# A change to a kernel

A Trainium2 kernel in Tile for eight cores. Each change is traced through the code before it is run; then its result is given, and at the end why.

## The inputs

From the reference program:

~~~python
D_MODEL = 2048
BATCH = 1
SEQ = 256
DEPTH = 1
HEAD_DIM = 128
A_Q_HEADS = 8
A_KV_HEADS = 2
A_REP = A_Q_HEADS // A_KV_HEADS
WINDOW = 128
BLOCK = 128
B_HEADS = 4
D_FF = 5632
ROPE_THETA = 10000.0
EPS = 1e-6
NEG_INF = -1e30
A_Q = A_Q_HEADS * HEAD_DIM
A_KV = A_KV_HEADS * HEAD_DIM
A_WIDTH = A_Q
B_QK = B_HEADS * 2 * HEAD_DIM
B_V = B_HEADS * 2 * HEAD_DIM
B_WIDTH = B_V
GATE_W = 2 * D_MODEL
W_IN_COLS = A_Q + 2 * A_KV + 2 * B_QK + B_V + GATE_W
SPLITS = tuple(np.cumsum([A_Q, A_KV, A_KV, B_QK, B_QK, B_V, D_MODEL])[:].tolist())
kernel_name = "hybrid_gated_window_gqa_diff_attn_macaron"
_drawn_inputs = setup_float32
def setup_float32(seed: int = 0) -> dict:
    key = jax.random.key(0)
    ks = jax.random.split(key, 24)
    L = DEPTH
    def nrm(k, shape, fan_in):
        return jax.random.normal(k, shape, jnp.float32) * (fan_in ** -0.5)
    def gain(k, dim):
        return 1.0 + 0.05 * jax.random.normal(k, (L, dim), jnp.float32)
    return {
        "x": jax.random.normal(ks[0], (BATCH, SEQ, D_MODEL), jnp.float32),
        "ffn1_pre_g": gain(ks[1], D_MODEL),
        "ffn1_w_gate": nrm(ks[2], (L, D_MODEL, D_FF), D_MODEL),
        "ffn1_w_up": nrm(ks[3], (L, D_MODEL, D_FF), D_MODEL),
        "ffn1_w_down": nrm(ks[4], (L, D_FF, D_MODEL), D_FF),
        "ffn1_post_g": gain(ks[5], D_MODEL),
        "mix_pre_g": gain(ks[6], D_MODEL),
        "w_in": nrm(ks[7], (L, D_MODEL, W_IN_COLS), D_MODEL),
        "gate_bias": 0.01 * jax.random.normal(ks[8], (L, GATE_W), jnp.float32),
        "sink_logit": 0.5 * jax.random.normal(ks[9], (L, A_Q_HEADS), jnp.float32),
        "lambda_q1": 0.1 * jax.random.normal(ks[10], (L, HEAD_DIM), jnp.float32),
        "lambda_k1": 0.1 * jax.random.normal(ks[11], (L, HEAD_DIM), jnp.float32),
        "lambda_q2": 0.1 * jax.random.normal(ks[12], (L, HEAD_DIM), jnp.float32),
        "lambda_k2": 0.1 * jax.random.normal(ks[13], (L, HEAD_DIM), jnp.float32),
        "subln_g": gain(ks[14], 2 * HEAD_DIM),
        "w_proj_a": nrm(ks[15], (L, A_WIDTH, D_MODEL), A_WIDTH),
        "w_proj_b": nrm(ks[16], (L, B_WIDTH, D_MODEL), B_WIDTH),
        "w_out": nrm(ks[17], (L, D_MODEL, D_MODEL), D_MODEL),
        "mix_post_g": gain(ks[18], D_MODEL),
        "ffn2_pre_g": gain(ks[19], D_MODEL),
        "ffn2_w_gate": nrm(ks[20], (L, D_MODEL, D_FF), D_MODEL),
        "ffn2_w_up": nrm(ks[21], (L, D_MODEL, D_FF), D_MODEL),
        "ffn2_w_down": nrm(ks[22], (L, D_FF, D_MODEL), D_FF),
        "ffn2_post_g": gain(ks[23], D_MODEL),
    }
def setup_float32(seed=0):
    import zlib
    import numpy as np
    out = dict(_drawn_inputs(seed))
    spreads = {}
    factors = {'gate_bias': 8.0, 'sink_logit': 8.0, 'ffn2_post_g': 3.646}
    for name, (base, spread) in spreads.items():
        noise = np.random.default_rng([zlib.crc32(name.encode()), seed]).standard_normal(out[name].shape)
        drawn = base * np.exp(spread * noise) if base else spread * noise
        out[name] = __import__('jax').numpy.asarray(drawn.astype(out[name].dtype))
    for name, factor in factors.items():
        out[name] = (out[name] * factor).astype(out[name].dtype)
    return out
def setup_inputs():
    return {k: jnp.asarray(v).astype(jnp.bfloat16) for k, v in setup_float32(0).items()}
~~~

## The kernel

This version passes the check below. Parts that the changes do not touch are left out, as marked.

~~~python
import math
import ml_dtypes
import numpy as np
from concourse import bass, mybir
BF = mybir.dt.bfloat16
F32 = mybir.dt.float32
I32 = mybir.dt.int32
ACTF = mybir.ActivationFunctionType
OP = mybir.AluOpType
AX = mybir.AxisListType
GROUPS = [list(range(8))]
D = 2048
EPS = 1e-6
SCALE = 128.0**-0.5
LAM_INIT = 0.8 - 0.6 * math.exp(0.0)
def input_shard_spec():
    ax = ("core_a", "core_b", "hbm")
    spec = {}
    for n in ("ffn1", "ffn2"):
        spec[n + "_w_gate"] = (None, None, ax)
        spec[n + "_w_up"] = (None, None, ax)
        spec[n + "_w_down"] = (None, ax, None)
    spec["w_proj_a"] = (None, None, ax)
    spec["w_proj_b"] = (None, None, ax)
    spec["w_out"] = (None, ax, None)
# ... lines 26 to 32 stand in the diff
    q, k = i[:, None], i[None, :]
    m = np.zeros((128, 2, 256), np.float32)
# ... lines 35 to 60 stand in the diff
        def big(shape=(128, 512), dt=F32):
# ... lines 62 to 78 stand in the diff
        )
        nc.gpsimd.dma_start(
            out=rows[98:100, :], in_=gb[0, bass.ds(pid * 256 + D, 256)].rearrange("(a p) -> a p", p=128)
        )
# ... lines 83 to 167 stand in the diff
        def gain(i):
            return gcol[:, i * 16 : (i + 1) * 16].unsqueeze(2).to_broadcast([128, 16, 16])
        xT = wp.tile([128, 16, 256], BF, tag="xTwq", name="xT")
# ... lines 171 to 179 stand in the diff
                for X in range(2):
                    c0 = (4 * j + kk) * 128
                    nc.tensor.transpose(
                        tp[:, kk, X * 128 : (X + 1) * 128], xs[:, X, c0 : c0 + 128], ident
                    )
            if j % 2 == 0:
# ... lines 186 to 203 stand in the diff
                    accum_out=sst[:, X, j : j + 1],
# ... lines 205 to 214 stand in the diff
            nc.tensor.matmul(
                rbp[:, X * 128 : (X + 1) * 128], lhsT=rx[:], rhs=identf, start=(X == 0), stop=(X == 1),
                skip_group_check=True,
# ... lines 218 to 223 stand in the diff
        for X in range(2):
            nc.vector.tensor_copy(out=xres[X][:], in_=xop[:, :, X * 16 : (X + 1) * 16])
        hT = [ap.tile([128, 256], BF, name=f"hT{i}") for i in range(6)]
# ... lines 227 to 231 left out
        def up_weight(grp, bank, g, kb):
            j, kk = kb // 4, kb % 4
# ... lines 234 to 238 left out
        def silu(bank_ps, i, c0, n, rbs):
            p0, p1 = (0, 1) if i < 5 else (0, 0)
            np_ = 128 if i < 5 else 64
            us = slice(0, 128) if i < 5 else slice(64, 128)
            gs = slice(0, np_)
            gate, upv = bank_ps[gs, p0, :], bank_ps[us, p1, :]
            if rbs is not None:
                zg = rp.tile([128, 256], BF, tag="zg", name="zg")
                zu = rp.tile([128, 256], BF, tag="zu", name="zu")
                nc.vector.tensor_tensor(out=zg[gs, 0:n], in0=gate, in1=rbs[gs, :], op=OP.mult)
                nc.vector.tensor_tensor(out=zu[gs, 0:n], in0=upv, in1=rbs[us, :], op=OP.mult)
                gate, upv = zg[gs, 0:n], zu[gs, 0:n]
            elif i == 5:
                zu = rp.tile([128, 256], BF, tag="zu", name="zu")
# ... lines 253 to 259 stand in the diff
            )
            nc.vector.tensor_tensor(out=hT[i][gs, c0 : c0 + n], in0=ww[gs, 0:n], in1=upv, op=OP.mult)
        def ffn_up(rhs_of, c0, n, rbs):
            for grp in range(2):
                blocks = up_blocks(grp)
                banks = [big((128, 2, n)) for _ in range(3)]
                for kb in range(16):
                    for bank, g, i in blocks:
                        nc.tensor.matmul(
                            banks[bank][:, g, :],
                            lhsT=up_weight(grp, bank, g, kb),
                            rhs=rhs_of(kb),
                            start=(kb == 0 and g == 0),
                            stop=(kb == 15 and (g == 1 or i == 5)),
                            skip_group_check=True,
                        )
# ... lines 276 to 292 stand in the diff
            ps = [big() for _ in range(4)]
            for k in range(kfirst):
                for n in range(4):
                    nc.tensor.matmul(ps[n][:], lhsT=lhs_of(k), rhs=rhs_of(k, n), start=(k == 0), stop=False)
# ... lines 297 to 305 left out
        def down(X, fsb):
            mm_rows(
# ... lines 308 to 311 left out
                fsb,
                3 if X == 0 else 0,
            )
        def a2a(cc, recv, fsb, sem, piece):
            cs = slice(piece * 1024, (piece + 1) * 1024)
# ... lines 317 to 383 stand in the diff
            def relayout(dst, src):
                for j in range(4):
                    nc.vector.tensor_copy(
# ... lines 387 to 481 stand in the diff
            nc.vector.tensor_reduce(out=sm[:, 0:2], in_=sc, axis=AX.X, op=OP.max)
            nc.vector.tensor_scalar(
                out=sm[:, 2:4], in0=sm[:, 0:2], scalar1=sink[:, 0:1], scalar2=-1.0, op0=OP.max, op1=OP.mult
# ... lines 485 to 503 left out
            for k in range(2):
                for q in range(2):
                    nc.tensor.transpose(
                        tA[:, k, q * 128 : (q + 1) * 128], pA[:, q, k * 128 : (k + 1) * 128], ident
                    )
            pAT = scr2[:, 512:1024].rearrange("p (a b) -> p a b", a=2)
            nc.vector.tensor_copy(out=pAT, in_=tA[:])
# ... lines 511 to 522 stand in the diff
            nc.tensor.matmul(lps[:], lhsT=onesf[:], rhs=lp[:, 0:2], start=True, stop=True)
            nc.scalar.activation(out=lp[:, 2:4], in_=lps[:], func=ACTF.Exp)
            nc.vector.scalar_tensor_tensor(
                out=lp[:, 4:5], in0=lp[:, 2:3], scalar=LAM_INIT, in1=lp[:, 3:4], op0=OP.add, op1=OP.subtract
            )
# ... lines 528 to 534 stand in the diff
            nc.vector.tensor_reduce(out=sb[:, 0:2], in_=sB[:], axis=AX.X, op=OP.max)
            nc.vector.tensor_scalar(
                out=sb[:, 2:4], in0=sb[:, 0:2], scalar1=-SCALE, scalar2=None, op0=OP.mult
# ... lines 538 to 546 left out
            t1 = scr2[:, 1536:2048].bitcast(F32)
# ... lines 548 to 554 left out
            tB = small([128, 2, 128], BF)
            for k in range(2):
                nc.tensor.transpose(tB[:, k, :], pB[:, k * 128 : (k + 1) * 128], ident)
            pBT = scr2[:, 2304:2560].rearrange("p (a b) -> p a b", a=2)
            nc.vector.tensor_copy(out=pBT, in_=tB[:])
# ... lines 560 to 570 stand in the diff
            )
            tO = small([128, 2, 128], BF)
            oBs = ap.tile([128, 2, 128], BF, name="oBs")
            for m in range(2):
                nc.tensor.transpose(tO[:, m, :], oBn[:, m * 128 : (m + 1) * 128], ident)
                nc.vector.tensor_scalar(
# ... lines 577 to 583 stand in the diff
                out=hb[:], in0=gcol[:, 96:100], scalar1=0.5, scalar2=None, op0=OP.mult
            )
            for c in range(4):
                gp = big((128, 256))
                for kb in range(16):
                    nc.tensor.matmul(
                        gp[:], lhsT=wgt[:, kb, c * 128 : (c + 1) * 128],
# ... lines 591 to 598 stand in the diff
            mT = ap.tile([128, 2, 256], BF, name="mT")
            pA_ps = big((128, 2, 256))
            for c in range(2):
                for k in range(8):
                    nc.tensor.matmul(
                        pA_ps[:, c, :], lhsT=wpa[:, k, c * 128 : (c + 1) * 128], rhs=oaa[:, k, :],
# ... lines 605 to 610 left out
            for X in range(2):
# ... lines 612 to 620 left out
                nc.vector.scalar_tensor_tensor(
                    out=uB[:, :, ts_], in0=tg[:, 2:4, ts_], scalar=1.0, in1=pB_ps[:], op0=OP.add, op1=OP.mult
                )
# ... lines 624 to 630 stand in the diff
        recv2 = [shared(f"sh_kv{X}", [128, D]) for X in range(2)]
        yall = [shared(t, [128, 8, 256]) for t in ("sh_oa", "sh_ob")]
        with tc.collective(
            replica_groups=GROUPS,
            shared_outs=[recv[0][:], recv[1][:], hall2[:], recv2[0][:], recv2[1][:], yall[0][:], yall[1][:]],
            sems=12,
        ) as cc:
            s = cc.sems
# ... lines 639 to 645 left out
                )
            wout(0, fsb[0])
            a2a(cc, recv[0], fsb[0], s[0], 0)
# ... lines 649 to 663 stand in the diff
            a2a(cc, recv2[0], fsb[0], s[7], 1)
# ... lines 665 to 671 stand in the diff
                ty = small([128, 2, 128], BF)
                for j in range(2):
                    nc.tensor.transpose(ty[:, j, :], yb[:, j, :, :].rearrange("p t k -> p (t k)"), ident)
# ... lines 675 to 685 left out
~~~

## The check

Each version is built for the chip and then run in the instruction-level simulator with its race detector on. The run must end, and the outputs must be finite and agree with the reference within bounds. A version can fail by a data race, a semaphore race, a deadlock, NaN or inf, wrong values, a read of memory that it has not written, or a refusal by the build. The simulator fills memory that was never written with NaN and refuses most reads of bytes that still belong to an earlier tile. Tile gives a tile its slot at its first write; tiles of one tag take their slots in the order in which the code first writes them, while other ready work may be reordered; a deadlock over slots is found when the kernel is built.

## Change 1, to the kernel above

~~~diff
--- before.py
+++ after.py
@@ -26,7 +26,7 @@
     spec["sink_logit"] = (None, ax)
     return spec
 def _bf16_table():
-    t = np.zeros((128, 128 + 16 + 512), np.float32)
+    t = np.zeros((128, 128 + 16 + 512 + 384), np.float32)
     t[:, 0:128] = np.eye(128)
     t[:, 128:144] = (np.arange(128)[:, None] % 16) == np.arange(16)[None, :]
     i = np.arange(128)
@@ -35,26 +35,31 @@
     m[:, 0, 128:256] = np.where(k <= q, 0.0, -1e30)
     m[:, 1, 0:128] = np.where(k >= q, 0.0, -1e30)
     t[:, 144:656] = m.reshape(128, 512)
+    t[:, 656:1040] = _rope_table()
     return t.astype(ml_dtypes.bfloat16)
-def _f32_table():
+def _rope_table():
     pos = np.arange(256, dtype=np.float32)
     inv = (10000.0 ** (-np.arange(0, 128, 2, dtype=np.float32) / 128)).astype(np.float32)
     ang = pos[:, None] * inv[None, :]
-    cs = np.stack([np.cos(ang), np.sin(ang), -np.sin(ang)], 1)
-    cs = cs.reshape(2, 128, 3, 64).transpose(1, 0, 2, 3)
-    return np.ascontiguousarray(
-        np.concatenate([cs.reshape(128, 384), np.eye(128)], 1).astype(np.float32)
-    )
+    cs = np.stack([np.cos(ang), -np.sin(ang), np.sin(ang)], 1)
+    return cs.reshape(2, 128, 3, 64).transpose(1, 0, 2, 3).reshape(128, 384)
 def kernel(tc, ins, outs):
     nc = tc.nc
     out = outs[0]
     pid = nc.partition_id()
     bft = nc.inline_tensor(_bf16_table(), name="bft")
-    f32t = nc.inline_tensor(_f32_table(), name="f32t")
+    f32t = nc.inline_tensor(np.eye(128, dtype=np.float32), name="f32t")
+    def after(one, other, sync=False):
+        cls = mybir.DependencyClass.Sync if sync else mybir.DependencyClass.NoSync
+        tc.add_manual_dep(
+            one.ins, other.ins.name, mybir.DependencyInfo(cls, mybir.DependencyReason.DATA), reason="order"
+        )
+        return one
     with (
         tc.sbuf_pool(name="w", bufs=1) as wp,
         tc.sbuf_pool(name="act", bufs=1) as ap,
         tc.sbuf_pool(name="rot", bufs=2) as rp,
+        tc.sbuf_pool(name="one", bufs=1) as rq,
         tc.psum_pool(name="big", bufs=6) as pb,
         tc.psum_pool(name="small", bufs=2) as psm,
     ):
@@ -62,17 +67,27 @@
             return pb.tile(list(shape), dt, tag="big", name="big")
         def small(shape, dt=F32):
             return psm.tile(list(shape), dt, tag="small", name="small")
-        bfc = ap.tile([128, 656], BF, name="bfc")
-        nc.scalar.dma_start(out=bfc[:], in_=bft[:, :])
+        bfc = ap.tile([128, 144], BF, name="bfc")
+        nc.scalar.dma_start(out=bfc[:], in_=bft[:, 0:144])
         ident = bfc[:, 0:128]
         sel = bfc[:, 128:144]
-        mask = bfc[:, 144:656]
+        rows1 = ap.tile([16, 128], BF, name="rows1")
+        nc.scalar.dma_start(out=rows1[:], in_=ins["ffn1_pre_g"][0].rearrange("(a p) -> a p", p=128))
+        xo = ap.tile([128, D], BF, tag="fsb1", name="xo")[0:32, :]
+        for X in range(2):
+            nc.gpsimd.dma_start(
+                out=xo[X * 16 : (X + 1) * 16, :], in_=ins["x"][0, bass.ds(pid * 16 + X * 128, 16), :]
+            )
+        identf_t = ap.tile([128, 128], F32, name="identf")
+        nc.gpsimd.dma_start(out=identf_t[:], in_=f32t[:, :])
+        identf = identf_t[:]
         rows = ap.tile([106, 128], BF, name="rows")
-        vecs = ["ffn1_pre_g", "ffn1_post_g", "mix_pre_g", "mix_post_g", "ffn2_pre_g", "ffn2_post_g"]
+        vecs = ["ffn1_post_g", "mix_pre_g", "mix_post_g", "ffn2_pre_g", "ffn2_post_g"]
         for i, v in enumerate(vecs):
             nc.gpsimd.dma_start(
-                out=rows[i * 16 : (i + 1) * 16, :], in_=ins[v][0].rearrange("(a p) -> a p", p=128)
-            )
+                out=rows[(i + 1) * 16 : (i + 2) * 16, :], in_=ins[v][0].rearrange("(a p) -> a p", p=128)
+            )
+        nc.gpsimd.dma_start(out=rows[0:16, :], in_=ins["ffn1_pre_g"][0].rearrange("(a p) -> a p", p=128))
         gb = ins["gate_bias"]
         nc.gpsimd.dma_start(
             out=rows[96:98, :], in_=gb[0, bass.ds(pid * 256, 256)].rearrange("(a p) -> a p", p=128)
@@ -83,85 +98,91 @@
         nc.gpsimd.dma_start(out=rows[100:102, :], in_=ins["subln_g"][0].rearrange("(a p) -> a p", p=128))
         for i, v in enumerate(["lambda_q1", "lambda_q2", "lambda_k1", "lambda_k2"]):
             nc.gpsimd.dma_start(out=rows[102 + i : 103 + i, :], in_=ins[v][0:1, :])
-        xo = ap.tile([128, D], BF, tag="fsb1", name="xo")[0:32, :]
-        for X in range(2):
-            nc.gpsimd.dma_start(
-                out=xo[X * 16 : (X + 1) * 16, :], in_=ins["x"][0, bass.ds(pid * 16 + X * 128, 16), :]
-            )
         sink = ap.tile([128, 1], BF, name="sink")
         nc.gpsimd.dma_start(out=sink[:], in_=ins["sink_logit"][0:1, 0:1].to_broadcast([128, 1]))
-        f32c = ap.tile([128, 512], F32, name="f32c")
-        nc.gpsimd.dma_start(out=f32c[:], in_=f32t[:, :])
-        rope = f32c[:, 0:384].rearrange("p (x c d) -> p x c d", x=2, c=3)
-        identf = f32c[:, 384:512]
+        mrt = ap.tile([128, 896], BF, name="mrt")
+        nc.gpsimd.dma_start(out=mrt[:], in_=bft[:, 144:1040])
+        mask = mrt[:, 0:512].rearrange("p (a b) -> p a b", a=2)
+        rope = mrt[:, 512:896].rearrange("p (x c d) -> p x c d", x=2, c=3)
         xs = wp.tile([128, 2, D], BF, tag="xwo", name="xs")
         wg1, wu1, w2 = {}, {}, {}
-        def load_up(n):
+        def up_loads(n):
             def view(w):
                 return ins[n + w][0].rearrange("(kb p) c -> p kb c", p=128)
             vg, vu = view("_w_gate"), view("_w_up")
+            todo = []
             for j in range(4):
                 ks = slice(4 * j, 4 * j + 4)
                 wg1[j] = wp.tile([128, 4, 384], BF, tag=f"wg1_{j}", name=f"wg1_{j}")
                 wu1[j] = wp.tile([128, 4, 384], BF, tag=f"wu1_{j}", name=f"wu1_{j}")
                 if n == "ffn1":
-                    nc.sync.dma_start(
-                        out=xs[:, :, j * 512 : (j + 1) * 512],
-                        in_=ins["x"][0, :, j * 512 : (j + 1) * 512].rearrange("(x p) c -> p x c", p=128),
-                    )
-                nc.sync.dma_start(out=wg1[j][:], in_=vg[:, ks, 0:384])
-                nc.sync.dma_start(out=wu1[j][:], in_=vu[:, ks, 0:384])
+                    todo.append(
+                        (
+                            xs[:, :, j * 512 : (j + 1) * 512],
+                            ins["x"][0, :, j * 512 : (j + 1) * 512].rearrange("(x p) c -> p x c", p=128),
+                        )
+                    )
+                todo.append((wg1[j][:], vg[:, ks, 0:384]))
+                todo.append((wu1[j][:], vu[:, ks, 0:384]))
             for j in range(4):
                 ks = slice(4 * j, 4 * j + 4)
                 w2[j] = wp.tile([128, 4, 704], BF, tag=f"w2_{j}", name=f"w2_{j}")
-                nc.sync.dma_start(out=w2[j][:, :, 0:320], in_=vg[:, ks, 384:704])
-                nc.sync.dma_start(out=w2[j][:, :, 384:704], in_=vu[:, ks, 384:704])
+                todo.append((w2[j][:, :, 0:320], vg[:, ks, 384:704]))
+                todo.append((w2[j][:, :, 384:704], vu[:, ks, 384:704]))
+            return todo
+        def up_tails():
+            for j in range(4):
                 nc.gpsimd.tensor_copy(out=w2[j][:, :, 320:384], in_=w2[j][:, :, 640:704])
         wd = {}
-        def load_down(n):
+        def down_loads(n):
+            todo = []
             for j in range(3):
                 wd[j] = wp.tile([128, 2, D], BF, tag=f"wd{j}", name=f"wd{j}")
                 for i in range(2):
                     k = 2 * j + i
-                    if k == 5:
-                        nc.gpsimd.memset(wd[j][64:128, i, :], 0.0)
-                        nc.sync.dma_start(out=wd[j][0:64, i, :], in_=ins[n + "_w_down"][0, 640:704, :])
-                    else:
-                        nc.sync.dma_start(
-                            out=wd[j][:, i, :], in_=ins[n + "_w_down"][0, k * 128 : (k + 1) * 128, :]
-                        )
-        load_up("ffn1")
-        load_down("ffn1")
+                    np_ = 64 if k == 5 else 128
+                    todo.append((wd[j][0:np_, i, :], ins[n + "_w_down"][0, k * 128 : k * 128 + np_, :]))
+            nc.gpsimd.memset(wd[2][64:128, 1, :], 0.0)
+            return todo
+        def load(todo, n=None, trig=None):
+            for dst, src in todo[:n]:
+                d = nc.sync.dma_start(out=dst, in_=src)
+                if trig is not None:
+                    after(d, trig, sync=True)
+            if n is not None:
+                del todo[:n]
+        load(up_loads("ffn1"))
+        up_tails()
+        load(down_loads("ffn1"))
         wi = ins["w_in"]
-        def wcols(start, n):
-            return wi[0, :, bass.ds(start, n)].rearrange("(kb p) c -> p kb c", p=128)
+        def wcols(start, n, k0=0, k1=16):
+            return wi[0, k0 * 128 : k1 * 128, bass.ds(start, n)].rearrange("(kb p) c -> p kb c", p=128)
         wqkv = wp.tile([128, 16, 448], BF, name="wqkv")
-        nc.sync.dma_start(out=wqkv[:, :, 0:128], in_=wcols(pid * 128, 128))
-        nc.sync.dma_start(out=wqkv[:, :, 128:256], in_=wcols(pid * 128 + 2560, 128))
-        nc.sync.dma_start(out=wqkv[:, :, 256:384], in_=wcols(pid * 128 + 3584, 128))
-        nc.sync.dma_start(out=wqkv[:, :, 384:448], in_=wcols(pid * 64 + 1024, 64))
+        wqkv_loads = []
+        for k0 in (0, 8):
+            ks = slice(k0, k0 + 8)
+            wqkv_loads.append((wqkv[:, ks, 0:192], wcols(pid * 192, 192, k0, k0 + 8)))
+            wqkv_loads.append((wqkv[:, ks, 192:448], wcols(pid * 256 + 2560, 256, k0, k0 + 8)))
+        load(wqkv_loads, 3)
         ones = ap.tile([128, 128], BF, name="ones")
         nc.vector.memset(ones[:], 1.0)
         onesf = ap.tile([128, 128], F32, name="onesf")
         nc.vector.memset(onesf[:], 1.0)
-        def rsqrt(dst, src, n, scale, eps, parts=128):
+        mhalf = ap.tile([128, 1], F32, name="mhalf")
+        nc.vector.memset(mhalf[:], -0.5)
+        epst = ap.tile([128, 1], F32, name="epst")
+        nc.vector.memset(epst[:], EPS)
+        act_state = {}
+        def act_tables(name, last):
+            act_state["set"] = after(nc.scalar.preload_act_table_set(name), last)
+        def rsqrt(dst, src, n, scale, parts=128):
             v = rp.tile([128, 16], F32, tag="nr_v", name="nr_v")[0:parts, 0:n]
-            i = rp.tile([128, 16], I32, tag="nr_i", name="nr_i")[0:parts, 0:n]
-            y = rp.tile([128, 16], F32, tag="nr_y", name="nr_y")[0:parts, 0:n]
-            b = rp.tile([128, 16], F32, tag="nr_b", name="nr_b")[0:parts, 0:n]
-            ve = nc.vector
-            ve.tensor_scalar(out=v, in0=src, scalar1=scale, scalar2=eps, op0=OP.mult, op1=OP.add)
-            ve.tensor_scalar(
-                out=i, in0=v.bitcast(I32), scalar1=1, scalar2=None, op0=OP.arith_shift_right
-            )
-            ve.tensor_scalar(
-                out=y.bitcast(I32), in0=i, scalar1=-1.0, scalar2=float(0x5F3759DF), op0=OP.mult, op1=OP.add
-            )
-            for it in range(3):
-                o = dst if it == 2 else y
-                ve.tensor_tensor(out=b, in0=y, in1=y, op=OP.mult)
-                ve.scalar_tensor_tensor(out=b, in0=b, scalar=-0.5, in1=v, op0=OP.mult, op1=OP.mult)
-                ve.scalar_tensor_tensor(out=o, in0=b, scalar=1.5, in1=y, op0=OP.add, op1=OP.mult)
+            i1 = nc.scalar.activation(out=v, in_=src, func=ACTF.Ln, scale=scale, bias=epst[0:parts, :])
+            i2 = nc.scalar.activation(out=dst, in_=v, func=ACTF.Exp, scale=-0.5)
+            after(i1, act_state["set"])
+            after(i2, act_state["set"])
+            act_state["ln"] = i2
+            return i2
         def bc(ap2, shape):
             return ap2.to_broadcast(list(shape))
         gcol = ap.tile([128, 106], F32, name="gcol")
@@ -171,9 +192,10 @@
         sst = ap.tile([128, 2, 4], F32, name="sst")
         r0 = ap.tile([128, 2], F32, name="r0")
         rb = ap.tile([128, 256], F32, name="rb")
-        gps = small([128, 106], BF)
-        nc.tensor.transpose(gps[:], rows[:], ident[0:106, 0:106])
-        nc.vector.tensor_copy(out=gcol[:], in_=gps[:])
+        gp1 = small([128, 16], BF)
+        nc.tensor.transpose(gp1[:], rows1[:], ident[0:16, 0:16])
+        g1col = ap.tile([128, 16], F32, name="g1col")
+        nc.vector.tensor_copy(out=g1col[:], in_=gp1[:])
         for j in range(4):
             tp = small([128, 4, 256], BF)
             for kk in range(4):
@@ -186,18 +208,18 @@
                 nc.vector.tensor_tensor(
                     out=xT[:, 4 * j : 4 * j + 4, :],
                     in0=tp[:],
-                    in1=gcol[:, 4 * j : 4 * j + 4].unsqueeze(2).to_broadcast([128, 4, 256]),
+                    in1=g1col[:, 4 * j : 4 * j + 4].unsqueeze(2).to_broadcast([128, 4, 256]),
                     op=OP.mult,
                 )
             else:
                 for kk in range(4):
                     kb = 4 * j + kk
                     nc.scalar.activation(
-                        out=xT[:, kb, :], in_=tp[:, kk, :], func=ACTF.Copy, scale=gcol[:, kb : kb + 1]
+                        out=xT[:, kb, :], in_=tp[:, kk, :], func=ACTF.Copy, scale=g1col[:, kb : kb + 1]
                     )
             for X in range(2):
-                jk = rp.tile([128, 512], BF, tag="junk", name="junk")
-                nc.scalar.activation(
+                jk = rq.tile([128, 512], BF, tag="junk", name="junk")
+                lastsq = nc.scalar.activation(
                     out=jk[:],
                     in_=xs[:, X, j * 512 : (j + 1) * 512],
                     func=ACTF.Square,
@@ -205,10 +227,11 @@
                 )
         ssum = ap.tile([128, 2], F32, name="ssum")
         nc.vector.tensor_reduce(out=ssum[:], in_=sst[:], axis=AX.X, op=OP.add)
-        rsqrt(r0[:], ssum[:], 2, 1.0 / D, EPS)
+        act_tables("natural_log_exp_and_others", lastsq)
+        act_tables("exp_and_others", rsqrt(r0[:], ssum[:], 2, 1.0 / D))
         rbp = small([128, 256])
         for X in range(2):
-            rx = rp.tile([128, 128], F32, tag="rx", name="rx")
+            rx = rq.tile([128, 128], F32, tag="rx", name="rx")
             nc.vector.tensor_scalar(
                 out=rx[:], in0=onesf[:], scalar1=r0[:, X : X + 1], scalar2=None, op0=OP.mult
             )
@@ -218,6 +241,9 @@
             )
         nc.vector.tensor_copy(out=rb[:], in_=rbp[:])
         xres = [ap.tile([128, 16, 16], F32, name=f"xres{X}") for X in range(2)]
+        gps = small([128, 106], BF)
+        nc.tensor.transpose(gps[:], rows[:], ident[0:106, 0:106])
+        nc.vector.tensor_copy(out=gcol[:], in_=gps[:])
         xop = small([128, 16, 32], BF)
         for kb in range(16):
             nc.tensor.transpose(xop[:, kb, :], xo[:, kb * 128 : (kb + 1) * 128], ident[0:32, 0:32])
@@ -253,7 +279,9 @@
                 nc.scalar.activation(out=zu[gs, 0:n], in_=upv, func=ACTF.Copy)
                 upv = zu[gs, 0:n]
             th = rp.tile([128, 256], BF, tag="th", name="th")
-            nc.scalar.activation(out=th[gs, 0:n], in_=gate, func=ACTF.Tanh, scale=0.5)
+            t = nc.scalar.activation(out=th[gs, 0:n], in_=gate, func=ACTF.Tanh, scale=0.5)
+            after(t, act_state["set"])
+            act_state["tanh"] = t
             ww = rp.tile([128, 256], BF, tag="ww", name="ww")
             nc.vector.scalar_tensor_tensor(
                 out=ww[gs, 0:n], in0=th[gs, 0:n], scalar=1.0, in1=gate, op0=OP.add, op1=OP.mult
@@ -276,17 +304,26 @@
                 for b in range(3):
                     silu(banks[b], grp * 3 + b, c0, n, rbs)
         ffn_up(lambda kb: xT[:, kb, :], 0, 256, rb[:])
+        act_tables("natural_log_exp_and_others", act_state["tanh"])
         wqb = wp.tile([128, 16, 256], BF, tag="xTwq", name="wqb")
-        nc.sync.dma_start(out=wqb[:], in_=wcols((pid // 2) * 256 + 1536, 256))
+        wqb_loads = [
+            (wqb[:, k : k + 8, :], wcols((pid // 2) * 256 + 1536, 256, k, k + 8)) for k in (0, 8)
+        ]
         wgt = wp.tile([128, 16, 512], BF, name="wgt")
-        nc.sync.dma_start(out=wgt[:, :, 0:256], in_=wcols(pid * 256 + 4608, 256))
-        nc.sync.dma_start(out=wgt[:, :, 256:512], in_=wcols(pid * 256 + 4608 + D, 256))
+        wgt_loads = [
+            (wgt[:, k : k + 8, g * 256 : (g + 1) * 256], wcols(pid * 256 + 4608 + g * D, 256, k, k + 8))
+            for g in (0, 1)
+            for k in (0, 8)
+        ]
         wpa = wp.tile([128, 8, 256], BF, name="wpa")
         wpb = wp.tile([128, 8, 256], BF, name="wpb")
-        nc.sync.dma_start(out=wpa[:], in_=ins["w_proj_a"][0].rearrange("(kb p) c -> p kb c", p=128))
-        nc.sync.dma_start(out=wpb[:], in_=ins["w_proj_b"][0].rearrange("(kb p) c -> p kb c", p=128))
         wo = wp.tile([128, 2, D], BF, tag="xwo", name="wo")
-        nc.sync.dma_start(out=wo[:], in_=ins["w_out"][0].rearrange("(kb p) c -> p kb c", p=128))
+        wp_loads = [
+            (wpa[:], ins["w_proj_a"][0].rearrange("(kb p) c -> p kb c", p=128)),
+            (wpb[:], ins["w_proj_b"][0].rearrange("(kb p) c -> p kb c", p=128)),
+            (wo[:, 0, :], ins["w_out"][0, 0:128, :]),
+            (wo[:, 1, :], ins["w_out"][0, 128:256, :]),
+        ]
         def shared(tag, shape):
             return ap.tile(list(shape), BF, tag=tag, name=tag)
         def mm_rows(X, lhs_of, rhs_of, nk, fsb, kfirst=0):
@@ -317,67 +354,111 @@
             inc = cc.remote_dma_broadcast_einops(
                 recv[:, cs], fsb[:, cs], remote_sem=sem, rearrange="R (S t) f -> S (R t) f"
             )
+            trig = cc.last_trigger
             cc.wait_inc(sem, inc, acquire=[recv[:, cs]])
+            return trig
         def ag(cc, dst, src, sem, pat="R p f -> S p R f"):
             inc = cc.remote_dma_broadcast_einops(dst, src, remote_sem=sem, repeat=pat)
+            trig = cc.last_trigger
             cc.wait_inc(sem, inc, acquire=[dst])
-        def sumsq_r(src, scale):
-            sq = rp.tile([128, 16, 16], BF, tag="sq", name="sq")
-            nc.scalar.activation(out=sq[:], in_=src, func=ACTF.Square)
-            ms = small([128, 16])
-            for kb in range(16):
-                nc.tensor.matmul(ms[:], lhsT=ones[:], rhs=sq[:, kb, :], start=(kb == 0), stop=(kb == 15))
-            r = rp.tile([128, 16], F32, tag="r", name="r")
-            rsqrt(r[:], ms[:], 16, scale / D, EPS)
-            return r[:].unsqueeze(1).to_broadcast([128, 16, 16])
-        def residual(X, recv, g_post, alpha, coef):
+            return trig
+        def reduced(recv):
             fp = small([128, 16, 16])
             for kb in range(16):
                 nc.tensor.matmul(
                     fp[:, kb, :], lhsT=recv[:, kb * 128 : (kb + 1) * 128], rhs=sel,
                     start=(kb == 0), stop=(kb == 15), skip_group_check=True,
                 )
+            return fp
+        def over_kb(r):
+            return r.unsqueeze(1).to_broadcast([128, 16, 16])
+        s0 = [ap.tile([128, 16], F32, name=f"s0_{X}") for X in range(2)]
+        def res_stats(X):
+            sq = rq.tile([128, 16, 16], BF, tag="sq0", name="sq0")
+            nc.gpsimd.tensor_tensor(out=sq[:], in0=xres[X][:], in1=xres[X][:], op=OP.mult)
+            ms = small([128, 16])
+            for kb in range(16):
+                nc.tensor.matmul(ms[:], lhsT=ones[:], rhs=sq[:, kb, :], start=(kb == 0), stop=(kb == 15))
+            nc.vector.tensor_copy(out=s0[X][:], in_=ms[:])
+        def residual(X, recv, g_post, alpha, coef, g_pre=None):
+            c = coef * alpha
+            fp = reduced(recv)
+            sq = rq.tile([128, 16, 3, 16], BF, tag="sq", name="sq")
+            nq = 3 if g_pre is not None else 1
+            nc.scalar.activation(out=sq[:, :, 0, :], in_=fp[:], func=ACTF.Square)
             fg = rp.tile([128, 16, 16], F32, tag="fg", name="fg")
             nc.vector.tensor_tensor(out=fg[:], in0=fp[:], in1=gain(g_post), op=OP.mult)
-            rbc = sumsq_r(fp[:], alpha * alpha)
+            if nq == 3:
+                nc.scalar.activation(out=sq[:, :, 2, :], in_=fg[:], func=ACTF.Square)
+                nc.vector.tensor_tensor(out=sq[:, :, 1, :], in0=fg[:], in1=xres[X][:], op=OP.mult)
+            ms = small([128, 3, 16])
+            for kb in range(16):
+                nc.tensor.matmul(
+                    ms[:, 0:nq, :], lhsT=ones[:], rhs=sq[:, kb, 0:nq, :], start=(kb == 0), stop=(kb == 15)
+                )
+            r = rp.tile([128, 16], F32, tag="r", name="r")
+            rsqrt(r[:], ms[:, 0, :], 16, alpha * alpha / D)
+            if nq == 3:
+                u = rp.tile([128, 16], F32, tag="u", name="u")
+                v = rp.tile([128, 16], F32, tag="v", name="v")
+                nc.vector.scalar_tensor_tensor(
+                    out=u[:], in0=ms[:, 2, :], scalar=0.5 * c, in1=r[:], op0=OP.mult, op1=OP.mult
+                )
+                nc.vector.tensor_tensor(out=u[:], in0=u[:], in1=ms[:, 1, :], op=OP.add)
+                nc.vector.scalar_tensor_tensor(
+                    out=u[:], in0=u[:], scalar=2.0 * c, in1=r[:], op0=OP.mult, op1=OP.mult
+                )
+                nc.vector.tensor_tensor(out=v[:], in0=u[:], in1=s0[X][:], op=OP.add)
+                r2 = rp.tile([128, 16], F32, tag="r2", name="r2")
+                rsqrt(r2[:], v[:], 16, 1.0 / D)
             nc.vector.scalar_tensor_tensor(
-                out=fg[:], in0=fg[:], scalar=coef * alpha, in1=rbc, op0=OP.mult, op1=OP.mult
+                out=fg[:], in0=fg[:], scalar=c, in1=over_kb(r[:]), op0=OP.mult, op1=OP.mult
             )
             nc.vector.tensor_tensor(out=xres[X][:], in0=xres[X][:], in1=fg[:], op=OP.add)
-        def next_norm(X, g_pre):
-            hg = rp.tile([128, 16, 16], F32, tag="hg", name="hg")
+            if nq == 1:
+                return None
+            hg = rq.tile([128, 16, 16], F32, tag="hg", name="hg")
             nc.vector.tensor_tensor(out=hg[:], in0=xres[X][:], in1=gain(g_pre), op=OP.mult)
-            rbc = sumsq_r(xres[X][:], 1.0)
             h = ap.tile([128, 256], BF, tag=f"hsend{X}", name=f"hsend{X}")
             nc.vector.tensor_tensor(
-                out=h[:].rearrange("p (k t) -> p k t", k=16), in0=hg[:], in1=rbc, op=OP.mult
+                out=h[:].rearrange("p (k t) -> p k t", k=16), in0=hg[:], in1=over_kb(r2[:]), op=OP.mult
             )
             return h
+        for X in range(2):
+            res_stats(X)
         fsb = [ap.tile([128, D], BF, tag=f"fsb{X}", name=f"fsb{X}") for X in range(2)]
         recv = [shared(f"sh_r{X}", [128, D]) for X in range(2)]
         hall = shared("sh_h", [128, 16, 256])
-        kva = [shared(f"sh_kv{X}", [128, 8, 320]) for X in range(2)]
+        kva = [shared(f"sh_ka{X}", [128, 1536]) for X in range(2)]
+        kvb = [shared(f"sh_kv{X}", [128, D]) for X in range(2)]
         oaa = shared("sh_oa", [128, 8, 256])
         oba = shared("sh_ob", [128, 8, 256])
         with tc.collective(
             replica_groups=GROUPS,
-            shared_outs=[recv[0][:], recv[1][:], hall[:], kva[0][:], kva[1][:], oaa[:], oba[:]],
-            sems=10,
+            shared_outs=[t[:] for t in (*recv, hall, *kva, *kvb, oaa, oba)],
+            sems=12,
         ) as cc:
             s = cc.sems
             down(0, fsb[0])
             a2a(cc, recv[0], fsb[0], s[0], 0)
-            a2a(cc, recv[0], fsb[0], s[1], 1)
+            tr = a2a(cc, recv[0], fsb[0], s[1], 1)
+            load(wqkv_loads, trig=tr)
+            load(wqb_loads, 1, tr)
             down(1, fsb[1])
-            residual(0, recv[0], 1, 0.5, 0.5)
-            h = next_norm(0, 2)
-            a2a(cc, recv[1], fsb[1], s[2], 0)
-            ag(cc, hall[:, 0:8, :], h[:], s[4])
-            a2a(cc, recv[1], fsb[1], s[3], 1)
-            residual(1, recv[1], 1, 0.5, 0.5)
-            h = next_norm(1, 2)
-            ag(cc, hall[:, 8:16, :], h[:], s[5])
-            load_up("ffn2")
+            tr = a2a(cc, recv[1], fsb[1], s[2], 0)
+            load(wqb_loads, trig=tr)
+            h = residual(0, recv[0], 1, 0.5, 0.5, 2)
+            tr = ag(cc, hall[:, 0:8, :], h[:], s[4])
+            load(wgt_loads, 2, tr)
+            tr = a2a(cc, recv[1], fsb[1], s[3], 1)
+            load(wgt_loads, 1, tr)
+            h = residual(1, recv[1], 1, 0.5, 0.5, 2)
+            tr = ag(cc, hall[:, 8:16, :], h[:], s[5])
+            load(wgt_loads, 1, tr)
+            act_tables("exp_and_others", act_state["ln"])
+            for X in range(2):
+                res_stats(X)
+            up2 = up_loads("ffn2")
             hc = wp.tile([128, 16, 256], BF, tag="wd0", name="hc")
             scr = wp.tile([128, 4096], BF, tag="wd1", name="scr")
             scr2 = wp.tile([128, 4096], BF, tag="wd2", name="scr2")
@@ -387,95 +468,93 @@
                         out=dst[:, 4 * j : 4 * j + 4, :].rearrange("p k (r t) -> p k r t", r=8),
                         in_=src[:, :, 64 * j : 64 * j + 64].rearrange("p r (k t) -> p k r t", k=4),
                     )
-            qaT = ap.tile([128, 256], BF, name="qaT")
-            def do_rope(dst, src, cos, sin, nsin, H, shape):
-                t1 = rp.tile([128, 256], F32, tag="rp1", name="rp1")[:, 0 : H * 128]
-                t2 = rp.tile([128, 256], F32, tag="rp2", name="rp2")[:, 0 : H * 128]
+            def do_rope(dst, src, H, tab):
+                t1 = rq.tile([128, 512], BF, tag="rp1", name="rp1")[:, 0 : H * 128]
+                t2 = rq.tile([128, 512], BF, tag="rp2", name="rp2")[:, 0 : H * 128]
                 t1 = t1.rearrange("p (h c d) -> p h c d", h=H, c=2)
                 t2 = t2.rearrange("p (h c d) -> p h c d", h=H, c=2)
+                def t(c):
+                    return tab[:, c, :].unsqueeze(1).to_broadcast([128, H, 64])
                 nc.vector.tensor_tensor(
-                    out=t1, in0=src, in1=cos.unsqueeze(2).to_broadcast([128, H, 2, 64]), op=OP.mult
-                )
-                nc.vector.tensor_tensor(out=t2[:, :, 0, :], in0=src[:, :, 1, :], in1=nsin, op=OP.mult)
-                nc.vector.tensor_tensor(out=t2[:, :, 1, :], in0=src[:, :, 0, :], in1=sin, op=OP.mult)
+                    out=t1, in0=src, in1=t(0).unsqueeze(2).to_broadcast([128, H, 2, 64]), op=OP.mult
+                )
+                nc.vector.tensor_tensor(out=t2[:, :, 0, :], in0=src[:, :, 1, :], in1=t(1), op=OP.mult)
+                nc.vector.tensor_tensor(out=t2[:, :, 1, :], in0=src[:, :, 0, :], in1=t(2), op=OP.mult)
                 nc.vector.tensor_tensor(out=dst, in0=t1, in1=t2, op=OP.add)
-            def rope_of(X, c, H):
-                return rope[:, X, c, :].unsqueeze(1).to_broadcast([128, H, 64])
             for X in range(2):
                 relayout(hc[:, :, X * 128 : (X + 1) * 128], hall[:, X * 8 : (X + 1) * 8, :])
                 ps = big((128, 448))
                 for kb in range(16):
                     nc.tensor.matmul(
-                        ps[:], lhsT=hc[:, kb, X * 128 : (X + 1) * 128], rhs=wqkv[:, kb, :], start=(kb == 0), stop=(kb == 15)
-                    )
-                pay = ap.tile([128, 320], BF, name=f"pay{X}")
-                nc.scalar.activation(out=pay[:, 128:320], in_=ps[:, 256:448], func=ACTF.Copy)
-                qk = rp.tile([128, 256], BF, tag="qk", name="qk")
-                do_rope(
-                    qk[:].rearrange("p (h c d) -> p h c d", h=2, c=2),
-                    ps[:, 0:256].rearrange("p (h c d) -> p h c d", h=2, c=2),
-                    rope_of(X, 0, 2), rope_of(X, 1, 2), rope_of(X, 2, 2), 2, None,
-                )
-                tp = small([128, 256], BF)
-                for i in range(2):
-                    nc.tensor.transpose(
-                        tp[:, i * 128 : (i + 1) * 128], qk[:, i * 128 : (i + 1) * 128], ident
-                    )
-                nc.vector.tensor_copy(out=pay[:, 0:128], in_=tp[:, 128:256])
-                nc.scalar.activation(
-                    out=qaT[:, X * 128 : (X + 1) * 128], in_=tp[:, 0:128], func=ACTF.Copy
-                )
-                ag(cc, kva[X][:], pay[:], s[6 + X])
+                        ps[:], lhsT=hc[:, kb, X * 128 : (X + 1) * 128], rhs=wqkv[:, kb, :],
+                        start=(kb == 0), stop=(kb == 15),
+                    )
+                pay = ap.tile([128, 448], BF, name=f"pay{X}")
+                nc.scalar.activation(out=pay[:, 192:448], in_=ps[:, 192:448], func=ACTF.Copy)
+                nc.vector.tensor_copy(out=pay[:, 0:192], in_=ps[:, 0:192])
+                ag(cc, kvb[X][:].rearrange("p (r c) -> p r c", r=8), pay[:, 192:448], s[6 + X])
+                tr = ag(cc, kva[X][:].rearrange("p (r c) -> p r c", r=8), pay[:, 0:192], s[8 + X])
+                if X == 0:
+                    load(wp_loads, 2, tr)
+                else:
+                    load(wp_loads, 2, tr)
+                    load(up2, 3, tr)
             hq = ap.tile([128, 16, 128], BF, tag="fsb0", name="hq")
             nc.vector.tensor_copy(out=hq[:], in_=hc[:, :, bass.ds((pid % 2) * 128, 128)])
-            rown = ap.tile([128, 3, 64], F32, name="rown")
+            rown = ap.tile([128, 3, 64], BF, name="rown")
             nc.vector.tensor_copy(
-                out=rown[:], in_=f32c[:, bass.ds((pid % 2) * 192, 192)].rearrange("p (c d) -> p c d", c=3)
+                out=rown[:],
+                in_=mrt[:, bass.ds((pid % 2) * 192 + 512, 192)].rearrange("p (c d) -> p c d", c=3),
             )
             qps = big((128, 256))
             for kb in range(16):
                 nc.tensor.matmul(
-                    qps[:], lhsT=hq[:, kb, :], rhs=wqb[:, kb, :],
-                    start=(kb == 0), stop=(kb == 15),
-                )
-            qb = rp.tile([128, 256], BF, tag="qk", name="qk")
-            def own(c):
-                return rown[:, c, :].unsqueeze(1).to_broadcast([128, 2, 64])
-            do_rope(
-                qb[:].rearrange("p (h c d) -> p h c d", h=2, c=2),
-                qps[:].rearrange("p (h c d) -> p h c d", h=2, c=2),
-                own(0), own(1), own(2), 2, None,
-            )
+                    qps[:], lhsT=hq[:, kb, :], rhs=wqb[:, kb, :], start=(kb == 0), stop=(kb == 15)
+                )
+            qraw = rq.tile([128, 256], BF, tag="qraw", name="qraw")
+            nc.scalar.activation(out=qraw[:], in_=qps[:], func=ACTF.Copy)
+            qb = rq.tile([128, 256], BF, tag="qk", name="qk")
+            def hcd(a, H):
+                return a.rearrange("p (h c d) -> p h c d", h=H, c=2)
+            do_rope(hcd(qb[:], 2), hcd(qraw[:], 2), 2, rown[:])
             tq = small([128, 256], BF)
             for i in range(2):
                 nc.tensor.transpose(tq[:, i * 128 : (i + 1) * 128], qb[:, i * 128 : (i + 1) * 128], ident)
             qbT = ap.tile([128, 256], BF, name="qbT")
             nc.scalar.activation(out=qbT[:], in_=tq[:], func=ACTF.Copy)
-            kvb = scr[:, 0:1024].rearrange("p (a b c) -> p a b c", a=2, b=2)
-            kar = ap.tile([128, 2, 2, 64], BF, name="kar")
-            va = ap.tile([128, 2, 2, 64], BF, name="va")
+            allT = ap.tile([128, 2, 4, 128], BF, name="allT")
+            va = ap.tile([128, 2, 128], BF, name="va")
+            vb = scr[:, 0:512].rearrange("p (x c) -> p x c", x=2)
             for X in range(2):
-                nc.vector.tensor_copy(out=kar[:, X], in_=kva[X][:, bass.ds((pid // 4) * 2, 2), 256:320])
-                nc.vector.tensor_copy(out=va[:, X], in_=kva[X][:, bass.ds((pid // 4) * 2 + 4, 2), 256:320])
-                nc.vector.tensor_copy(out=kvb[:, X], in_=kva[X][:, bass.ds((pid // 2) * 2, 2), 0:256])
-            kr = ap.tile([128, 2, 2, 64], BF, name="kr")
-            do_rope(kr[:], kar[:], rope[:, :, 0, :], rope[:, :, 1, :], rope[:, :, 2, :], 2, None)
-            tk = small([128, 256], BF)
-            for X in range(2):
-                nc.tensor.transpose(
-                    tk[:, X * 128 : (X + 1) * 128], kr[:, X].rearrange("p a b -> p (a b)"), ident
-                )
-            kaT = ap.tile([128, 256], BF, name="kaT")
-            nc.scalar.activation(out=kaT[:], in_=tk[:], func=ACTF.Copy)
+                raw = rq.tile([128, 512], BF, tag="raw", name="raw")
+                nc.vector.tensor_copy(out=raw[:, 256:512], in_=kvb[X][:, bass.ds((pid // 2) * 256, 256)])
+                nc.vector.tensor_copy(out=raw[:, 0:128], in_=kva[X][:, bass.ds(pid * 128, 128)])
+                nc.vector.tensor_copy(
+                    out=raw[:, 128:256], in_=kva[X][:, bass.ds((pid // 4) * 128 + 1024, 128)]
+                )
+                nc.scalar.activation(
+                    out=vb[:, X], in_=kvb[X][:, bass.ds((pid // 2) * 256 + 1024, 256)], func=ACTF.Copy
+                )
+                nc.scalar.activation(
+                    out=va[:, X], in_=kva[X][:, bass.ds((pid // 4) * 128 + 1280, 128)], func=ACTF.Copy
+                )
+                rot = rq.tile([128, 512], BF, tag="rot", name="rot")
+                do_rope(hcd(rot[:], 4), hcd(raw[:], 4), 4, rope[:, X])
+                tk = small([128, 512], BF)
+                for i in range(4):
+                    nc.tensor.transpose(
+                        tk[:, i * 128 : (i + 1) * 128], rot[:, i * 128 : (i + 1) * 128], ident
+                    )
+                nc.vector.tensor_copy(out=allT[:, X].rearrange("p a b -> p (a b)"), in_=tk[:])
             sA = big((128, 2, 256))
             for q in range(2):
                 nc.tensor.matmul(
-                    sA[:, q, :], lhsT=qaT[:, q * 128 : (q + 1) * 128], rhs=kaT[:],
+                    sA[:, q, :], lhsT=allT[:, q, 0, :], rhs=allT[:, :, 1, :],
                     start=(q == 0), stop=(q == 1), skip_group_check=True,
                 )
             sc = scr[:, 2048:3072].bitcast(F32).rearrange("p (a b) -> p a b", a=2)
             nc.vector.scalar_tensor_tensor(
-                out=sc, in0=sA[:], scalar=SCALE, in1=mask.rearrange("p (a b) -> p a b", a=2),
+                out=sc, in0=sA[:], scalar=SCALE, in1=mask,
                 op0=OP.mult, op1=OP.add,
             )
             sm = ap.tile([128, 16], F32, name="sm")
@@ -511,12 +590,13 @@
             oA = big((128, 256))
             for k in range(2):
                 nc.tensor.matmul(
-                    oA[:], lhsT=va[:, k].rearrange("p a b -> p (a b)"), rhs=pAT[:, k, :],
+                    oA[:], lhsT=va[:, k], rhs=pAT[:, k, :],
                     start=(k == 0), stop=(k == 1),
                 )
             oAs = ap.tile([128, 256], BF, name="oAs")
             nc.scalar.activation(out=oAs[:], in_=oA[:], func=ACTF.Copy)
-            ag(cc, oaa[:], oAs[:], s[8])
+            tr = ag(cc, oaa[:], oAs[:], s[10])
+            load(up2, 2, tr)
             lp = ap.tile([128, 8], F32, name="lp")
             nc.vector.tensor_tensor(out=lp[:, 0:2], in0=gcol[:, 102:104], in1=gcol[:, 104:106], op=OP.mult)
             lps = small([128, 2])
@@ -528,7 +608,7 @@
             sB = big((128, 2, 256))
             for m in range(2):
                 nc.tensor.matmul(
-                    sB[:, m, :], lhsT=qbT[:, m * 128 : (m + 1) * 128], rhs=kvb[:, :, m, 0:128],
+                    sB[:, m, :], lhsT=qbT[:, m * 128 : (m + 1) * 128], rhs=allT[:, :, 2 + m, :],
                     start=(m == 0), stop=(m == 1), skip_group_check=True,
                 )
             sb = ap.tile([128, 16], F32, name="sb")
@@ -560,11 +640,14 @@
             oB = big((128, 256))
             for k in range(2):
                 nc.tensor.matmul(
-                    oB[:], lhsT=pBT[:, k, :], rhs=kvb[:, k, :, 128:256], start=(k == 0), stop=(k == 1)
+                    oB[:], lhsT=pBT[:, k, :], rhs=vb[:, k], start=(k == 0), stop=(k == 1)
                 )
             jb = scr2[:, 2560:2816]
             nc.scalar.activation(out=jb, in_=oB[:], func=ACTF.Square, accum_out=sb[:, 9:10])
-            rsqrt(sb[:, 10:11], sb[:, 9:10], 1, 1.0 / 256, EPS)
+            nc.vector.tensor_scalar(
+                out=sb[:, 11:12], in0=sb[:, 9:10], scalar1=1.0 / 256, scalar2=EPS, op0=OP.mult, op1=OP.add
+            )
+            nc.gpsimd.tensor_tensor(out=sb[:, 10:11], in0=sb[:, 11:12], in1=mhalf[:], op=OP.pow)
             oBn = scr2[:, 2816:3072]
             nc.vector.tensor_scalar(
                 out=oBn, in0=oB[:], scalar1=sb[:, 10:11], scalar2=1.0 - LAM_INIT, op0=OP.mult, op1=OP.mult
@@ -577,7 +660,8 @@
                     out=oBs[:, m, :], in0=tO[:, m, :], scalar1=gcol[:, 100 + m : 101 + m], scalar2=None,
                     op0=OP.mult,
                 )
-            ag(cc, oba[:], oBs[:].rearrange("p a b -> p (a b)"), s[9])
+            tr = ag(cc, oba[:], oBs[:].rearrange("p a b -> p (a b)"), s[11])
+            load(up2, 8, tr)
             tg = scr[:, 1024:2048].rearrange("p (a b) -> p a b", a=4)
             hb = ap.tile([128, 4], F32, name="hb")
             nc.vector.tensor_scalar(
@@ -591,8 +675,11 @@
                         rhs=hc[:, kb, :],
                         start=(kb == 0), stop=(kb == 15),
                     )
-                nc.scalar.activation(
-                    out=tg[:, c, :], in_=gp[:], func=ACTF.Tanh, scale=0.5, bias=hb[:, c : c + 1]
+                act_state["tanh"] = after(
+                    nc.scalar.activation(
+                        out=tg[:, c, :], in_=gp[:], func=ACTF.Tanh, scale=0.5, bias=hb[:, c : c + 1]
+                    ),
+                    act_state["set"],
                 )
             uA = scr[:, 3072:3584].rearrange("p (a b) -> p a b", a=2)
             uB = scr[:, 3584:4096].rearrange("p (a b) -> p a b", a=2)
@@ -624,7 +711,9 @@
                 nc.vector.tensor_tensor(
                     out=mT[:, :, ts_], in0=uA[:, :, ts_], in1=uB[:, :, ts_], op=OP.add
                 )
-        load_down("ffn2")
+        up_tails()
+        down2 = down_loads("ffn2")
+        act_tables("natural_log_exp_and_others", act_state["tanh"])
         fsb = [ap.tile([128, D], BF, tag=f"fsb{X}", name=f"fsb{X}") for X in range(2)]
         recv = [shared(f"sh_r{X}", [128, D]) for X in range(2)]
         hall2 = shared("sh_h", [128, 16, 256])
@@ -649,15 +738,19 @@
             a2a(cc, recv[0], fsb[0], s[1], 1)
             wout(1, fsb[1])
             a2a(cc, recv[1], fsb[1], s[2], 0)
-            a2a(cc, recv[1], fsb[1], s[3], 1)
+            tr = a2a(cc, recv[1], fsb[1], s[3], 1)
+            load(up2, 1, tr)
             for X in range(2):
-                residual(X, recv[X], 3, 0.5, 1.0)
-                h = next_norm(X, 4)
-                ag(cc, hall2[:, X * 8 : (X + 1) * 8, :], h[:], s[4 + X])
+                h = residual(X, recv[X], 3, 0.5, 1.0, 4)
+                tr = ag(cc, hall2[:, X * 8 : (X + 1) * 8, :], h[:], s[4 + X])
+                load(up2, 1 if X == 0 else 99, tr)
+            load(down2, trig=tr)
+            act_tables("exp_and_others", act_state["ln"])
             for X in range(2):
                 ffn_up(
                     lambda kb: hall2[:, X * 8 : (X + 1) * 8, kb * 16 : (kb + 1) * 16], X * 128, 128, None
                 )
+            act_tables("natural_log_exp_and_others", act_state["tanh"])
             fsb = [ap.tile([128, D], BF, tag=f"fsb{X}", name=f"fsb{X}") for X in range(2)]
             down(0, fsb[0])
             a2a(cc, recv2[0], fsb[0], s[6], 0)
@@ -665,7 +758,7 @@
             down(1, fsb[1])
             def finish(X):
                 residual(X, recv2[X], 5, 0.5, 0.5)
-                yb = rp.tile([128, 2, 16, 8], BF, tag="yb", name="yb")
+                yb = rq.tile([128, 2, 16, 8], BF, tag="yb", name="yb")
                 nc.vector.tensor_copy(
                     out=yb[:], in_=xres[X][:].rearrange("p (k j) t -> p j t k", j=2)
                 )
~~~

### Trace

1. Hunks in order:
 - Tables: `bft` grows to 1040 columns and takes the rope table in bf16; `f32t` becomes a 128×128 identity.
 - Helper `after` and pool `one` (`rq`) are new.
 - `bfc` shrinks to 144 columns; `rows1`, `identf` and `mrt` are new tiles; the `xo` loads move earlier.
 - `load_up` splits into `up_loads` (a list of DMAs) and `up_tails` (Pool copies in `w2`); `load_down` becomes `down_loads`; `load` issues a list, optionally behind a trigger.
 - `wqkv` becomes 192 + 256 columns and loads in k halves.
 - `rsqrt` becomes Ln and Exp on ScalarE with table preloads.
 - Gains: `g1col` serves `xT`; the `gcol` transpose moves later.
 - `residual` absorbs `next_norm`, with `res_stats` and `s0`.
 - First collective: 12 semaphores, `kva` and `kvb`, rope after the gather, `allT`, `va`, `vb`.
 - Subnorm uses a Pool `pow`.
 - Second collective: `up_tails()` before it, the rest of `up2` and `down2` inside it.

2. Tables. Columns 0:144 hold the identity and `sel`, 144:656 the mask, 656:1040 the rope table. `mrt` takes 144:1040, which is 896 columns, so the mask is 0:512 and rope 512:896. The own-row read `(pid % 2) * 192 + 512` ends at 896. The order is cos, -sin, sin. `do_rope` multiplies half 1 by `t(1)` into half 0 and half 0 by `t(2)` into half 1, which is the rotation. Consistent.

3. Gains. `vecs` lost its first name, and its rows moved to `(i + 1) * 16`, so rows 16:96 hold the other five; rows 0:16 come from the added DMA. Rows 96:106 are still loaded. `gcol` is therefore complete. Its first readers come after its new copy: `residual` uses `gain(1)` inside the collective. `g1col` is written by `nc.vector.tensor_copy(out=g1col[:], in_=gp1[:])` before the `xT` loop. Closed.

4. Do the projection columns add up? Core r loads columns 192r to 192r+191 of the first 1536, and 2560+256r onward of the 2048 that start at 2560. Gathered by rank, `kva` is q 0:1024, k 1024:1280, v 1280:1536. `kvb` is k 0:1024, v 1024:2048. For pid = 7 the reads are q 896:1024, k 1152:1280, v 1408:1536, kB 768:1024 and vB 1792:2048. All are in bounds and are the right heads. `allT[:, X]` holds q, k, kB0, kB1; `sA` uses 0 and 1, `sB` uses 2 + m. Closed.

5. Norm algebra. With c = coef·alpha, the new row is x + c·r·fg. Its square sum is s0 + 2cr(fg·x) + c²r²(fg·fg). The code computes u = (0.5c·m2·r + m1)·2c·r, which equals the last two terms. `sq` is written in planes 0, 1 and 2 when `nq == 3`, and only plane 0 is read when `nq == 1`. `s0` is refreshed by the second pair of `res_stats` calls before the second collective. `ms` is 48 fp32 per partition, inside one bank; the Trainium skill's PSUM page allows 512 per matmul output. Each chain opens with start at kb = 0 and covers the same columns throughout. Closed.

6. `rsqrt`: `act_tables("natural_log_exp_and_others", lastsq)` precedes the first Ln, and `i1` and `i2` are tied to the last preload. The Trainium skill's ScalarE page says that this set holds both exp and ln. Tanh is tied to the reload of `exp_and_others`, which that page lists with tanh. The added Pool `pow` reads SBUF only: `sb` and `mhalf`, both written earlier. Whether Pool takes `pow` is something the Trainium skill does not say.

7. Space. Growth: `sh_ka` 2×3072 bytes new, `sh_kv` 2×(4096−5120), `pay` 2×256, plus `allT`. Reductions: `f32c`, and single buffers for `junk`, `rx`, `hg`, `yb` and the rope temporaries. The net change is small and the total cannot be formed.

8. `up_loads("ffn1")`: `load(up_loads("ffn1"))` issues everything, and only then does `up_tails()` copy `w2[j][:, :, 640:704]` to `[:, :, 320:384]`. Each source has been written by `todo.append((w2[j][:, :, 384:704], vu[:, ks, 384:704]))`. For ffn1 the order is right.

9. For ffn2, is every `w2` source written before `up_tails()`? The list has, for j = 0..3, `wg1` and `wu1`: indices 0 to 7. Then for j = 0..3 it has the gate part and the up part of `w2[j]`: index 8 + 2j is columns 0:320 and 9 + 2j is columns 384:704. In all 16 entries.
 - `load(up2, 3, tr)` runs only in the X = 1 branch: indices 0–2.
 - `load(up2, 2, tr)` after s[10]: indices 3–4.
 - `load(up2, 8, tr)` after s[11]: indices 5–12.
 Thirteen are issued in the first collective. `del todo[:n]` leaves indices 13, 14 and 15.

10. Then `up_tails()` stands before the second collective, ahead of `down2 = down_loads("ffn2")`. Its four trips:
 - j = 0: source written by index 9, issued. Good.
 - j = 1: source written by index 11, issued. Good.
 - j = 2: source is columns 640:704 of `w2[2]`. Only index 12, columns 0:320, has been issued. Index 13, which writes 384:704, comes at `load(up2, 1, tr)` after s[3] in the second collective.
 - j = 3: neither index 14 nor 15 has been issued. The Pool copy is itself the first write of this `w2_3` tile, and its source has no writer yet.

11. Could the framework move the copy after the later DMAs? Dependencies are tracked in program order. A read traced before a write to the same bytes makes the later DMA wait for the read, never the reverse. `up_tails` adds no manual edge, and none of the later loads is a predecessor of the copy. Nor does the name `w2[j]` point to the old tile: `up_loads("ffn2")` rebinds `w2[j]` to the new tile when the list is built. So the copy reads the new tile. Under it lie ffn1's bytes, in the one slot of `w2_2` or `w2_3`, with `bufs=1`.

12. Is the bad strip used? The body of `up_weight` is left out, but the earlier passing order copied after both loads. The reads alone are faults under the check, whatever is done with the strip.

13. The remaining places. `down_loads` memsets `wd[2][64:128, 1, :]`, and the DMA of k = 5 writes the disjoint partitions 0:64. That slot belonged to `scr2`, whose last visible use is before the memset. `load(down2, trig=tr)` issues all six entries before `down`. For the other lists: `wqkv_loads` has 4 entries (3 + the rest), `wqb_loads` 2 (1 + 1), `wgt_loads` 4 (2 + 1 + 1), `wp_loads` 4 (2 + 2). All are spent before their matmuls. Semaphores s[0] to s[11] are each used once in the first collective, matching `sems=12`.

14. Weighing. The unordered case of step 10 is certain on every schedule and every core: the Pool copies for j = 2 and 3 read columns of the new `w2` tiles that no traced instruction has written, over bytes of the ffn1 tiles. The simulator should refuse that read before any output is compared. Wrong values would be the later consequence, and a refusal by the builder over the unwritten source or over Pool `pow` is the smaller alternative. The forecast is a read of bytes that were not written for this tile.

Verdict before the run: it reads memory that it has not written, or goes out of bounds (chance of passing: 4 in 100).

### Result

The version read memory that it had not written, or went out of bounds.

~~~text
concourse.bass_interp.WorkerFailure: Worker process crashed during simulation: 1 (exit code 1), 2 (exit code 1), 3 (exit code 1), 4 (exit code 1), 5 (exit code 1), 6 (exit code 1), 7 (exit code 1), 8 (exit code 1)
Worker 1 raised RuntimeError: Attempt to read data for sbuf tensor w2_2_874 (id: 136) accessed memory that's potentially conflicting with
- w2_2_157 (line 129, id: 24)
(The other workers' errors are in this exception's `raised`, and on stderr.)
~~~

## Trying a fix

Step 10 found it. `w2_2_874` (id 136) is ffn2's tile for j = 2, and `w2_2_157` (id 24, line 129) is ffn1's in the same slot. `up_tails()` must follow every entry of `up2` and precede `ffn_up`; every list is complete after `load(down2, trig=tr)`.

~~~diff
--- before.py
+++ after.py
@@ -712,5 +712,4 @@
                     out=mT[:, :, ts_], in0=uA[:, :, ts_], in1=uB[:, :, ts_], op=OP.add
                 )
-        up_tails()
         down2 = down_loads("ffn2")
         act_tables("natural_log_exp_and_others", act_state["tanh"])
@@ -746,4 +745,5 @@
                 load(up2, 1 if X == 0 else 99, tr)
             load(down2, trig=tr)
+            up_tails()
             act_tables("exp_and_others", act_state["ln"])
             for X in range(2):
~~~

The loop's X = 1 call takes up to 99 entries, so indices 13 to 15 are traced before the copies, and each copy waits for its source. `ffn_up` comes later and reads complete tiles. No tile, semaphore or byte is added. The Pool copies now stand inside the collective, but the loads they await depend only on earlier triggers. What remains is a fault that the crash hid, in the second collective or in the values. Chance of passing: 77 in 100.

The patched version passed the check.

The run confirms that `up_tails()` after the last entries of `up2` reads written bytes, and that Pool `pow` and the rest of the change pass as a whole; the patched version was not run on a chip. The patch cures the fault and keeps the portioned loads. It gives up the early place of the copies for j = 0 and 1, whose sources were already issued. The printed lines show no other place to mend.

## Why change 1 failed

The deciding rule is the check's own: a version can fail by a read of memory that it has not written, and most reads of bytes that still belong to an earlier tile are refused. Tile orders a read only behind writes traced before it. Before the change, `load_up` traced each Pool copy directly after both loads of `w2[j]`, so every copy had its source.

By the code the strip would be wrong on a chip too: the copies for j = 2 and 3 would take ffn1's columns, and the later DMAs write 0:320 and 384:704, never 320:384 again. `up_weight` is left out, so which matmul uses the strip is not shown.

The trace in hindsight. Steps 9 and 10 decided it: the count 3 + 2 + 8 = 13 against 16 entries shows which sources are still unissued, and step 11 rules out a reordering that would save the read. The printed error shows j = 2 only; the read for j = 3 rests on the code.

Step 7 formed no space total and step 6 left Pool `pow` open. The patched version keeps both and passed, so the build and the simulator accept them. That pass settles nothing about a chip. Step 12 did not need the left-out body of `up_weight`, since the read fails the check by itself.

To carry over. When a block of loads is turned into a list issued in portions, check that the entries issued before each helper include every one that writes the bytes it reads.
